# A change to a kernel

A Trainium2 kernel in Tile. Each change is traced through the code before it is run; then its result is given, and at the end why.

## The inputs

From the reference program:

~~~python
D_MODEL = 1024
BATCH = 1
SEQ = 256
DEPTH = 2
HEAD_DIM = 64
A_HEADS = 4
A_CONFIGS = ((128, 1), (512, 4), (2048, 16))
B_HEADS = 4
B_KV_HEADS = 2
B_WINDOW = 128
ROPE_THETA = 150000.0
C_HEADS = 8
C_KV_HEADS = 2
CMP_BLOCK = 32
CMP_STRIDE = 16
CMP_HIDDEN = 256
SEL_BLOCK = 64
SEL_TOPK = 16
C_WINDOW = 512
BLOCK = 128
REL_BUCKETS = 32
REL_MAX_DIST = 2048
D_FF = 4 * D_MODEL
MIX_WIDTH = (A_HEADS + B_HEADS + C_HEADS) * HEAD_DIM
DN_ALPHA = (2 * DEPTH) ** 0.25
DN_BETA = (8 * DEPTH) ** -0.25
LN_EPS = 1e-5
NEG = -1e30
FORCE = 1e4
IN_WIDTHS = (
    A_HEADS * HEAD_DIM, A_HEADS * HEAD_DIM, A_HEADS * HEAD_DIM,
    B_HEADS * HEAD_DIM, B_KV_HEADS * HEAD_DIM, B_KV_HEADS * HEAD_DIM,
    C_HEADS * HEAD_DIM,
    C_KV_HEADS * HEAD_DIM, C_KV_HEADS * HEAD_DIM,
    C_KV_HEADS * HEAD_DIM, C_KV_HEADS * HEAD_DIM,
    C_KV_HEADS * HEAD_DIM, C_KV_HEADS * HEAD_DIM,
    C_HEADS * 3,
)
N_IN = sum(IN_WIDTHS)
_drawn_inputs = setup_inputs
def setup_inputs(seed: int = 0) -> dict:
    key = jax.random.key(seed)
    ks = jax.random.split(key, 16)
    f32 = jnp.float32
    nrm = lambda k, shape, s: jax.random.normal(k, shape, f32) * s
    return {
        "x": nrm(ks[0], (BATCH, SEQ, D_MODEL), 1.0),
        "c": nrm(ks[1], (BATCH, D_MODEL), 1.0),
        "positions": jnp.broadcast_to(jnp.arange(SEQ, dtype=jnp.int32), (BATCH, SEQ)),
        "w_in": nrm(ks[2], (DEPTH, D_MODEL, N_IN), D_MODEL ** -0.5),
        "w_out": nrm(ks[3], (DEPTH, MIX_WIDTH, D_MODEL), DN_BETA * MIX_WIDTH ** -0.5),
        "rel_bias": nrm(ks[4], (REL_BUCKETS, A_HEADS + C_HEADS), 0.2),
        "sinks": nrm(ks[5], (DEPTH, B_HEADS), 1.0),
        "cmp_pos": nrm(ks[6], (DEPTH, 2, CMP_BLOCK, HEAD_DIM), 0.1),
        "cmp_w1": nrm(ks[7], (DEPTH, 2, CMP_BLOCK * HEAD_DIM, CMP_HIDDEN), (CMP_BLOCK * HEAD_DIM) ** -0.5),
        "cmp_w2": nrm(ks[8], (DEPTH, 2, CMP_HIDDEN, HEAD_DIM), CMP_HIDDEN ** -0.5),
        "mlp_w1": nrm(ks[9], (DEPTH, D_MODEL, D_FF), D_MODEL ** -0.5),
        "mlp_w2": nrm(ks[10], (DEPTH, D_FF, D_MODEL), DN_BETA * D_FF ** -0.5),
        "ada_w": nrm(ks[11], (DEPTH, D_MODEL, 6 * D_MODEL), 0.1 * D_MODEL ** -0.5),
        "ada_b": nrm(ks[12], (DEPTH, 6 * D_MODEL), 0.01),
        "ln_g": 1.0 + nrm(ks[13], (DEPTH, 2, D_MODEL), 0.02),
        "ln_b": nrm(ks[14], (DEPTH, 2, D_MODEL), 0.02),
    }
def setup_inputs(seed=0):
    import zlib
    import numpy as np
    out = dict(_drawn_inputs(seed))
    spreads = {}
    factors = {'rel_bias': 4.184, 'sinks': 8.0, 'cmp_pos': 5.082, 'ada_b': 4.644}
    for name, (base, spread) in spreads.items():
        noise = np.random.default_rng([zlib.crc32(name.encode()), seed]).standard_normal(out[name].shape)
        drawn = base * np.exp(spread * noise) if base else spread * noise
        out[name] = __import__('jax').numpy.asarray(drawn.astype(out[name].dtype))
    for name, factor in factors.items():
        out[name] = (out[name] * factor).astype(out[name].dtype)
    return out
~~~

## The kernel

This version passes the check below. Parts that the changes do not touch are left out, as marked.

~~~python
import math
from contextlib import ExitStack
import numpy as np
import concourse.bass as bass
import concourse.tile as tile
from concourse import mybir
from concourse._compat import with_exitstack
F32 = mybir.dt.float32
F32R = mybir.dt.float32r
I32 = mybir.dt.int32
AF = mybir.ActivationFunctionType
OP = mybir.AluOpType
AX = mybir.AxisListType
PSUM = bass.MemoryType.PSUM
DRAM = bass.MemoryType.DRAM
S, D, DEPTH, FF, N_IN = 256, 1024, 2, 4096, 2584
KC = D // 128
NCMP = 15
BIG = 1e30
LN_EPS = 1e-5
RT2 = math.sqrt(2.0)
GELU_C = math.sqrt(2.0 / math.pi)
NTOE = 384
SPARES = (('w', 'P', 'qk'), ('w', 'qk', 'P', 'mx'))
EARLY = 3
FO = (1, 3)
WARM = 8
TURN = 6
ORDER = ('kv0..21s4.3sa5.s.Acb.6.B7C..Ee', '.ts..q0412...ss3s.kva5cb.67AB.E..Ce')
GV = ('v', 'h', 'v', 'v', 'v')
START = ('', 'r', 'e', '', '', '', '', '', 'cbbpb')
GROUPS = ((0, 4, 0), (4, 8, 32))
_c = lambda o, n=64: list(range(o, o + n))
T_TILES = (
    [_c(1792, 128), _c(1920, 128), _c(2048, 128), _c(2304, 128)]
    + [_c(1280 + 64 * g) + _c(1280 + 64 * (g + 4)) for g in range(4)]
    + [_c(768 + 64 * t) + _c(768 + 64 * (t + 2)) for t in range(2)]
    + [_c(1024, 128), _c(0, 128), _c(128, 128), _c(256, 128), _c(384, 128)]
)
VC_COLS = _c(2176, 128) + _c(2432, 128) + _c(2560, 24)
VAB_COLS = _c(512, 256) + _c(1152, 128)
NVC, NVAB = len(VC_COLS), len(VAB_COLS)
_FIRST = [c for t in T_TILES[:10] for c in t] + VC_COLS
NFIRST = len(_FIRST)
_LATE = [("t10", 0, 8, T_TILES[10]), ("vab0", 0, 4, VAB_COLS), ("vab1", 4, 4, VAB_COLS),
         ("t11", 0, 8, T_TILES[11] + T_TILES[12]), ("t13", 0, 8, T_TILES[13] + T_TILES[14])]
CHUNKS = [[(f"k{k}", k, 1, _FIRST) for k in range(KC)] + _LATE,
          [("vc0", 0, 6, VC_COLS), ("vc1", 6, 2, VC_COLS)]
          + [(f"t{t}", 0, 8, T_TILES[t] + T_TILES[t + 1]) for t in (0, 2, 4, 6, 8)] + _LATE]
CHUNK_OFF = [{}, {}]
# ... lines 51 to 55 left out
W_IN_SIZE = _o
MIX_ROWS = ([r for g in range(4) for r in _c(512 + 64 * g) + _c(512 + 64 * (g + 4))]
            + [r for t in range(2) for r in _c(256 + 64 * t) + _c(256 + 64 * (t + 2))]
            + _c(0, 256))
ADA = {1: (1024, 1536, 0, 512), 2: (4096, 4608, 3072, 3584)}
GATE = {3: 2048, 4: 5120}
def _consts():
    i = np.arange(128)
    ident = np.eye(128, dtype=np.float32)
    swap64 = np.zeros((128, 128), np.float32)
    swap64[(i + 64) % 128, i] = 1.0
# ... lines 67 to 75 left out
    freq = (np.float32(150000.0) ** (-np.arange(half, dtype=np.float32) / half)).astype(np.float32)
    frq = freq[i % 32][:, None]
    sgn = np.where(i % 64 < 32, -1.0, 1.0).astype(np.float32)[:, None]
    mhalf = np.full((128, 1), -0.5, np.float32)
    sel = (i[:, None] % 32 == np.arange(32)[None, :]).astype(np.float32)
    vmask = (i[:, None] // 16 == np.arange(8)[None, :]).astype(np.float32)
    return np.concatenate([swap64, swap32, maskb, cmask, cval, frq, sgn, mhalf, sel, vmask, ident[::-1]], axis=1)
def _onehot():
    d = (NTOE - 1 - 127) - np.arange(NTOE) + 0
    d = 255 - np.arange(NTOE)
    dd = np.maximum(d, 1).astype(np.float32)
    large = 16 + (np.log(dd / 16) / math.log(2048 / 16) * 16).astype(np.int32)
    b = np.where(d < 16, np.maximum(d, 0), np.minimum(large, 31))
    out = np.zeros((33, 2, NTOE), np.float32)
# ... lines 90 to 97 left out
CO = dict(swap64=0, swap32=128, maskb=256, cmask=512, cval=544, frq=576, sgn=577, mhalf=578, sel=579, vmask=611, flip=619)
NCO = 747
P1 = dict(c=0, ab0=8, sel2=24, ident=26)
NP1 = 154
P2 = dict(ab=0, ln=48, pos=96, w2=160, sink=672)
NP2 = 680
@with_exitstack
def trunk_kernel(ctx: ExitStack, tc: tile.TileContext, a):
    nc = tc.nc
    pool = lambda name, bufs=1, **k: ctx.enter_context(tc.tile_pool(name=name, bufs=bufs, **k))
# ... lines 108 to 110 left out
    spl = pool("spl", 10)
    att = pool("att")
    sm = pool("sm", 3)
    ps = pool("ps", 2, space=PSUM)
    dr = pool("dr", space=DRAM)
    p1 = cst.tile([128, NP1], F32, name="p1")
    nc.sync.dma_start(p1, a["p1"])
    frs = cst.tile([128, 2], F32, name="frs")
    nc.sync.dma_start(frs, a["co"][:, CO["frq"]:CO["frq"] + 2])
    pi32 = att.tile([128, S], I32, name="pi32", tag="pTc", bufs=2)
    nc.sync.dma_start(pi32, bass.AP(tensor=a["positions"].tensor, offset=a["positions"].offset, ap=[[0, 128], [1, S]]))
    def rawload(src, n=2048):
        t = raw.tile([128, 2048], F32, name="raw", tag="raw")
        nc.sync.dma_start(t[:, :n], src)
        return t
    def flat(src, off, n):
        return bass.AP(tensor=src.tensor, offset=src.offset + off, ap=[[n, 128], [1, n]])
    co = cst.tile([128, NCO], F32, name="co")
    ident = p1[:, P1["ident"]:P1["ident"] + 128]
    sw64, sw32 = co[:, 0:128], co[:, 128:256]
    cc = lambda k, n: co[:, CO[k]:CO[k] + n]
    p2 = cst.tile([128, NP2], F32, name="p2")
    pp = lambda k, o, n: p2[:, P2[k] + o:P2[k] + o + n]
    se = cst.tile([128, 3, KC], F32, name="se")
    cT = p1[:, 0:KC]
    nc.scalar.activation(se[:, 0], cT, AF.Exp, scale=-1.0)
    nc.vector.tensor_scalar(se[:, 0], se[:, 0], 1.0, None, op0=OP.add)
    nc.vector.reciprocal(se[:, 1], se[:, 0])
    nc.vector.tensor_tensor(se[:, 2], cT, se[:, 1], op=OP.mult)
    silu = se[:, 2]
    nc.vector.tensor_scalar(p1[:, 8:24:2], p1[:, 8:24:2], 1.0, None, op0=OP.add)
    crep = cst.tile([128, KC, 32], F32, name="crep")
    nc.vector.tensor_copy(crep, se[:, 2][:, :, None].to_broadcast([128, KC, 32]))
    hT = big.tile([128, 2, KC, S], F32R, name="hT")
    ones = cst.tile([128, 32], F32, name="ones")
    nc.vector.memset(ones, 1.0)
    ROUND = {}
    def gemv_mm(gv, t, kc, j, cols, width, start, stop):
        return nc.tensor.matmul(gv[32 * j:32 * j + 32, :width], crep[:, kc, :], t[:, cols:cols + width],
                         start=start, stop=stop, tile_position=(0, 32 * j), skip_group_check=True)
    SPARE = dict(P=4, qk=3, mx=4, u2=11)
    def parts(t, n, eng=None, tag="w"):
        if tag == "w":
            hi, lo = (spl.tile([128, 1024], F32R, name=k, tag="w")[:, :n] for k in ("whi", "wlo"))
        else:
            m = 512 if tag == "u2" else 1024
            hi, lo = (att.tile([128, m], F32R, name=k, tag=tag, bufs=SPARE[tag])[:, :n] for k in ("whi", "wlo"))
        nc.scalar.activation(hi, t, AF.Copy)
        (eng or nc.vector).tensor_tensor(lo, t, hi.bitcast(F32), op=OP.subtract)
        return hi, lo
    def split(t, rows, n):
        out = []
        for piece in pieces(t, rows, n, out):
            piece()
        return out
    def wide(t, small=False):
        hs = [slice(0, 512), slice(512, 1024)]
        if small:
            return [[parts(t[:, i * 1024 + h * 512:i * 1024 + h * 512 + 512], 512, None, "u2") for h in range(2)]
                    for i in range(2)]
        return [[(hi[:, s], lo[:, s]) for s in hs] for hi, lo in split(t, 2, 1024)]
    def pieces(t, rows, n, out, step=None):
        step = step or 1024 // n
        def piece(i, k):
            def run(eng=None, tag="w"):
                hi, lo = parts(t[:, i * n:(i + k) * n], k * n, eng, tag)
                out.extend((hi[:, j * n:(j + 1) * n], lo[:, j * n:(j + 1) * n]) for j in range(k))
            return run
        return [piece(i, min(step, rows - i)) for i in range(0, rows, step)]
    def gemv(l, r, dve=None, early=0):
        gate = r in GATE
# ... lines 182 to 184 left out
        if both:
            acc = [spl.tile([128, D], F32, name="av", tag="w") for _ in range(2)]
        elif dve:
            acc = [att.tile([128, D], F32, name="qk", tag="qk", bufs=3) for _ in range(1 if gate else 2)]
        ahead = []
        for st in range(KC // nk):
# ... lines 191 to 195 left out
            for k in range(nk):
# ... lines 197 to 213 left out
                if kc == (KC // 2 if both else 0):
                    gv = ps.tile([128, 512], F32, name="gv", tag="pt")
# ... lines 216 to 218 left out
        if dve:
            if not both:
                gv = ps.tile([128, 512], F32, name="gv", tag="pt")
# ... lines 222 to 227 left out
        if gate:
# ... lines 229 to 233 left out
            gd = dr.tile([4, 256], F32, name=f"gd{l}{r}")
            nc.sync.dma_start(gd, rs[0:128:32, :256])
            G = big.tile([128, D], F32, name="G")
# ... lines 237 to 239 left out
        tp = ps.tile([128, 4, 128], F32, name="tp", tag="pt")
        for i in range(4):
            nc.tensor.transpose(tp[:, i, :], rs[:, i * 128:(i + 1) * 128], ident)
        md = sm.tile([128, 4, 4], F32, name="md")
# ... lines 244 to 246 left out
        sb = sm.tile([128, 2, 4, 2], F32, name="sb", bufs=3)
# ... lines 248 to 254 left out
    def filler(k):
        for _ in range(k):
            while fill:
                try:
                    next(fill[0])
                    break
                except StopIteration:
                    fill.pop(0)
    SUMS = []
    def first_h(kc):
        gv = ps.tile([128, 512], F32, name="gv", tag="pt")
        tp = gv[:, 256:512].rearrange("p (b t) -> p b t", b=2)
        t = rawload(a["ada0"][kc])
        if kc % 2 == 0:
            nc.sync.dma_start(x[:, :, kc * 128:kc * 128 + 256], a["x"][:, :, kc * 128:kc * 128 + 256])
        for k in range(KC):
            for s in range(2):
                j = 2 * (k % 2) + s
                end = gemv_mm(gv, t, k, j, (k * 2 + s) * 128, 128, k < 2, k >= KC - 2)
        rs = u2("rs")
        SUMS.append(nc.scalar.activation(rs[:, :128], gv[:, :128], AF.Copy).ins)
        yield end.ins
        for b in range(2):
            nc.tensor.transpose(tp[:, b], x[:, b, kc * 128:kc * 128 + 128], ident)
        nc.tensor.matmul(gv[:, 128:130], rs[:, :128], p1[:, 24:26], start=True, stop=True)
        md = sm.tile([128, 2], F32, name="md0")
        nc.vector.tensor_tensor(md, gv[:, 128:130], p1[:, 8 + 2 * kc:10 + 2 * kc], op=OP.add)
        nc.scalar.activation(hT[:, 0, kc], gv[:, 256:512], AF.Identity, bias=md[:, 1:2], scale=md[:, 0:1])
        h32 = u2("h32")[:, :S]
        nc.vector.tensor_scalar(h32, gv[:, 256:512], md[:, 0:1], md[:, 1:2], op0=OP.mult, op1=OP.add)
        nc.vector.tensor_tensor(hT[:, 1, kc], h32, hT[:, 0, kc].bitcast(F32), op=OP.subtract)
        yield
    def first_load(kc):
        off, _, n = CHUNK_OFF[0][f"k{kc}"]
        src = flat(a["w_in"][0], off, n)
        out = []
        for c, m in ((0, 768), (768, n - 768)):
            t = att.tile([128, 1024], F32, name="w0", tag="mx", bufs=4)
            out.append((t[:, :m], m))
            last = nc.sync.dma_start(t[:, :m], src[:, c:c + m])
        return out, last.ins
    def first_chunk(kc, ts, prs, vs):
        with tc.issue_after(SUMS[kc]):
            ws = [parts(t, m) for t, m in ts]
        for pr, o in enumerate(prs):
            hi, lo = ws[pr // 3]
            for i in range(2):
                c = slice((2 * pr % 6 + i) * 128, (2 * pr % 6 + i + 1) * 128)
                nc.tensor.matmul(o[:, i], hi[:, c], hT[:, 0, kc], start=kc == 0 and i == 0, stop=False,
                                 skip_group_check=True)
                nc.tensor.matmul(o[:, i], hi[:, c], hT[:, 1, kc], start=False, stop=False, skip_group_check=True)
                nc.tensor.matmul(o[:, i], lo[:, c], hT[:, 0, kc], start=False, stop=kc == KC - 1,
                                 skip_group_check=True)
            yield
        hi, lo = (w[:, 512:] for w in ws[1])
        for b, o in enumerate(vs):
            v_mm(o, b, kc, hi, lo)
        yield
    def wchunk(l, name):
        off, nk, n = CHUNK_OFF[l][name]
        t = rawload(flat(a["w_in"][l], off, nk * n), nk * n)
        return split(t, nk, n)
    def t_pair(w, n=2):
        o = ps.tile([128, n, S], F32, name="mm", tag="mm")
        for i in range(n):
            c = slice(i * 128, (i + 1) * 128)
            for kc in range(KC):
                hi, lo = w[kc]
                nc.tensor.matmul(o[:, i], hi[:, c], hT[:, 0, kc], start=kc == 0, stop=False, skip_group_check=True)
                nc.tensor.matmul(o[:, i], hi[:, c], hT[:, 1, kc], start=False, stop=False, skip_group_check=True)
                nc.tensor.matmul(o[:, i], lo[:, c], hT[:, 0, kc], start=False, stop=kc == KC - 1,
                                 skip_group_check=True)
        return o
    def t_pair2(w, dst):
        for i in range(2):
            o = ps.tile([128, 2, S], F32, name="mm2", tag="mm")
            c = slice(i * 128, (i + 1) * 128)
            for kc in range(KC):
                hi, lo = w[kc]
                nc.tensor.matmul(o, hi[:, c], hT[:, :, kc], start=kc == 0, stop=False, skip_group_check=True)
                nc.tensor.matmul(o[:, 0], lo[:, c], hT[:, 0, kc], start=False, stop=kc == KC - 1,
                                 skip_group_check=True)
            nc.scalar.activation(dst[:, i], o[:, 1], AF.Copy)
            nc.vector.tensor_tensor(dst[:, i], dst[:, i], o[:, 0], op=OP.add)
    def v_mm(o, b, kc, hi, lo):
        t = slice(b * 128, (b + 1) * 128)
        nc.tensor.matmul(o, hT[:, 0, kc, t], hi, start=kc == 0, stop=False)
        nc.tensor.matmul(o, hT[:, 0, kc, t], lo, start=False, stop=False)
        nc.tensor.matmul(o, hT[:, 1, kc, t], hi, start=False, stop=kc == KC - 1)
    def v_tile(ws, b, n):
        o = ps.tile([128, n], F32, name="mmv", tag="mm")
        t = slice(b * 128, (b + 1) * 128)
        for x_, w_ in ((0, 0), (1, 0), (0, 1)):
            for kc in range(KC):
                nc.tensor.matmul(o, hT[:, x_, kc, t], ws[kc][w_], start=kc == 0 and x_ + w_ == 0,
                                 stop=kc == KC - 1 and w_ == 1)
        return o
    class Norm:
        def __init__(self, b, halves, G, lnb):
            self.b, self.halves, self.G, self.lnb = b, halves, G, lnb
            self.st = sm.tile([128, 2, 6], F32, name="st")
        def half(self, h):
            self.times(h)
            self.sums(h)
            self.spread(h)
        def times(self, h):
            nc.vector.tensor_tensor(self.halves[h], self.halves[h], self.G[:, h * 512:(h + 1) * 512], op=OP.mult)
        def sums(self, h):
            s = slice(h * 512, (h + 1) * 512)
            nc.vector.scalar_tensor_tensor(self.halves[h], x[:, self.b, s], RT2, self.halves[h], op0=OP.mult, op1=OP.add)
        def spread(self, h):
            nc.vector.bn_stats(self.st[:, h], self.halves[h])
        def stats(self):
            mv = self.mv = sm.tile([128, 2], F32, name="mv")
            nc.vector.bn_aggr(mv, self.st)
            ve = self.ve = sm.tile([128, 4], F32, name="ve")
            nc.vector.tensor_scalar(ve[:, 0:1], mv[:, 1:2], LN_EPS, None, op0=OP.add)
            nc.vector.tensor_scalar(ve[:, 3:4], mv[:, 0:1], -1.0, None, op0=OP.mult)
            nc.gpsimd.tensor_tensor(ve[:, 1:2], ve[:, 0:1], cc("mhalf", 1), op=OP.pow)
        def scaled(self):
            mv, ve = self.mv, self.ve
            r = self.r = new_P().rearrange("p g k -> p (g k)")
            nc.scalar.activation(ve[:, 2:3], ve[:, 3:4], AF.Copy, scale=ve[:, 1:2])
            nc.scalar.activation(r[:, 512:], self.halves[1], AF.Identity, bias=ve[:, 2:3], scale=ve[:, 1:2])
            nc.vector.tensor_scalar(r[:, :512], self.halves[0], mv[:, 0:1], ve[:, 1:2], op0=OP.subtract, op1=OP.mult)
        def keep(self, eng):
            for i, op in enumerate((OP.mult, OP.add)):
                eng.tensor_tensor(x[:, self.b], (self.r, x[:, self.b])[i], self.lnb[:, i], op=op)
        def store(self):
            for h in range(2):
                s = slice(h * 512, (h + 1) * 512)
                nc.sync.dma_start(a["out"][0, self.b * 128:(self.b + 1) * 128, s], x[:, self.b, s])
    def load_ln(l, s):
        t = big.tile([128, 2, D], F32, name="lnb", bufs=1)
        for i, k in enumerate(("ln_g", "ln_b")):
            src = a[k]
            nc.sync.dma_start(t[:, i], bass.AP(tensor=src.tensor, offset=src.offset + (2 * l + s) * D,
                                               ap=[[0, 128], [1, D]]))
        return t
    class MakeH:
        def __init__(self, b, n, sb):
            self.t, self.n, self.sb = slice(b * 128, (b + 1) * 128), n, sb
            self.tp = [None, None]
        def turn(self, jj):
            tp = self.tp[jj] = ps.tile([128, 4, 128], F32, name="tp", tag="pt")
            for i in range(4):
                nc.tensor.transpose(tp[:, i, :], self.n.r[:, (jj * 4 + i) * 128:(jj * 4 + i + 1) * 128], ident)
        def modulate(self, jj):
            tp, sb = self.tp[jj], self.sb
            for i in range(4):
                s_, b_ = sb[:, 0, i, jj:jj + 1], sb[:, 1, i, jj:jj + 1]
                if jj:
                    nc.scalar.activation(tp[:, i], tp[:, i], AF.Identity, bias=b_, scale=s_)
                else:
                    nc.vector.tensor_scalar(tp[:, i], tp[:, i], s_, b_, op0=OP.mult, op1=OP.add)
        def high(self, jj):
            return nc.scalar.activation(hT[:, 0, jj * 4:jj * 4 + 4, self.t], self.tp[jj], AF.Copy)
        def low(self, jj):
            ks = slice(jj * 4, jj * 4 + 4)
            return nc.vector.tensor_tensor(hT[:, 1, ks, self.t], self.tp[jj], hT[:, 0, ks, self.t].bitcast(F32),
                                    op=OP.subtract)
    def transition(products, accs, G, lnb, rnd, weights, spare, work):
        N = [Norm(b, accs[b], G, lnb) for b in range(2)]
        H = [MakeH(b, N[b], ROUND[rnd]) for b in range(2)]
        E = mybir.EngineType
# ... lines 420 to 471 left out
    def last_norm(products, accs, G, lnb):
        N = [Norm(b, accs[b], G, lnb) for b in range(2)]
        E = mybir.EngineType
        def store(n, c0, c1):
            nc.sync.dma_start(a["out"][0, n.b * 128:(n.b + 1) * 128, c0:c1], x[:, n.b, c0:c1])
        def on_pool(n, c0, c1):
            for i, op in enumerate((OP.mult, OP.add)):
                nc.gpsimd.tensor_tensor(x[:, n.b, c0:c1], (n.r[:, c0:c1], x[:, n.b, c0:c1])[i], lnb[:, i, c0:c1], op=op)
            store(n, c0, c1)
        n, m = N
        m.st = sm.tile([128, 4, 6], F32, name="st4", bufs=1)
        with tc.manual_schedule(engines={E.DVE, E.Pool}):
# ... lines 484 to 500 left out
            A = new_P().rearrange("p g k -> p (g k)")[:, :512]
            nc.vector.scalar_tensor_tensor(A, x[:, 1, 512:], RT2, m.halves[1], op0=OP.mult, op1=OP.add)
            Q = [ps.tile([128, 256], F32, name="last", tag="mm") for _ in range(2)]
# ... lines 504 to 512 left out
            nc.scalar.activation(r, Q[1][:, 64:], AF.Identity, bias=m.ve[:, 3:4])
            nc.gpsimd.tensor_tensor(r, r, lnb[:, 0, 832:], op=OP.mult)
            nc.scalar.activation(r, r, AF.Copy, scale=m.ve[:, 1:2])
            nc.gpsimd.tensor_tensor(x[:, 1, 832:], r, lnb[:, 1, 832:], op=OP.add)
            cuts = ((0, 512, m.halves[0]), (512, 768, Q[0]), (768, 832, Q[1][:, :64]))
            for c0, c1, o in cuts:
# ... lines 519 to 523 left out
    bias = cst.tile([128, 12, 256], F32, name="bias")
    cosT = cst.tile([128, S], F32, name="cosT")
    sinT = cst.tile([128, S], F32, name="sinT")
    def bias_rows():
        oh = new_P().rearrange("p g k -> p (g k)")[:33, :2 * NTOE].rearrange("p (g n) -> p g n", g=2)
        nc.sync.dma_start(oh, a["oh"])
        rb = cst.tile([33, 64], F32, name="rb")
        nc.vector.memset(rb, 1.0)
        for h0, n, c in GROUPS:
            nc.sync.dma_start(rb[0:32, c:c + n], a["rel_bias"][:, h0:h0 + n])
        o = ps.tile([128, 512], F32, name="bt", tag="pt")
        for g, (h0, n, c) in enumerate(GROUPS):
            nc.tensor.matmul(o[c:c + 32, :NTOE], rb[:, c:c + 32], oh[:, g, :], start=True, stop=True,
                             tile_position=(0, c), skip_group_check=True)
        v = u2("bv")[:64, :NTOE]
        nc.vector.tensor_copy(v, o[:64, :NTOE])
        out = []
        for g, (h0, n, c) in enumerate(GROUPS):
            d = dr.tile([8, NTOE], F32, name=f"bd{g}")
            nc.gpsimd.dma_start(d[:n], v[c:c + n])
            out.append(d)
        return out
    def bias_tables(bd):
        for g, h0, n in ((1, 4, 4), (1, 8, 4), (0, 0, 4)):
            d = bd[g]
            nc.sync.dma_start(bias[:, h0:h0 + n],
                              bass.AP(tensor=d.tensor, offset=d.offset + (4 * NTOE if h0 == 8 else 0),
                                      ap=[[1, 128], [NTOE, n], [1, 256]]))
            yield
    def rope_tables():
        t = new_P()
        an, k, f = t[:, 0], t[:, 1], t[:, 2]
        nc.vector.tensor_copy(an, pi32)
        nc.vector.tensor_scalar(an, an, frs[:, 0:1], None, op0=OP.mult)
        magic = 1.5 * 2 ** 23
        nc.vector.tensor_scalar(k, an, 1.0 / (2 * math.pi), magic, op0=OP.mult, op1=OP.add)
        nc.vector.tensor_scalar(k, k, magic, None, op0=OP.subtract)
        c1 = 6.28125
        c2 = float(np.round((2 * math.pi - c1) * 2 ** 20) / 2 ** 20)
        c3 = 2 * math.pi - c1 - c2
        for c in (c1, c2, c3):
            nc.vector.scalar_tensor_tensor(an, k, -c, an, op0=OP.mult, op1=OP.add)
        nc.vector.scalar_tensor_tensor(f, an, -1.0, an, op0=OP.mult, op1=OP.max)
        nc.vector.tensor_scalar(f, f, -1.0, math.pi / 2, op0=OP.mult, op1=OP.add)
        nc.scalar.activation(cosT, f, AF.Sin)
        nc.vector.tensor_scalar(k, an, -1.0, math.pi, op0=OP.mult, op1=OP.add)
        nc.vector.tensor_tensor(f, an, k, op=OP.min)
        nc.vector.tensor_scalar(k, an, -1.0, -math.pi, op0=OP.mult, op1=OP.add)
        nc.vector.tensor_tensor(f, f, k, op=OP.max)
        nc.scalar.activation(sinT, f, AF.Sin)
        nc.vector.tensor_scalar(sinT, sinT, frs[:, 1:2], None, op0=OP.mult)
    def softmax_head(s, P, mask, init, negm, den):
        nc.vector.tensor_tensor_reduce(out=P, in0=s, in1=mask, scale=1.0, scalar=init,
                                       op0=OP.add, op1=OP.min, accum_out=negm)
        nc.scalar.activation(P, P, AF.Exp, bias=negm, scale=-1.0, accum_out=den)
    def scale_P(act, P, by):
        if act:
            nc.scalar.activation(P, P, AF.Copy, scale=by)
        else:
            nc.vector.tensor_scalar(P, P, by, None, op0=OP.mult)
    def transposed(P, kb):
        tp = ps.tile([128, 4, 128], F32, name="tp", tag="pt")
        for g in range(4):
            nc.tensor.transpose(tp[:, g, :], P[:, g, kb * 128:(kb + 1) * 128], ident)
        pT = u2("pT")
        nc.scalar.activation(pT, tp.rearrange("p g q -> p (g q)"), AF.Copy)
        return pT
    def u2(name):
        return att.tile([128, 512], F32, name=name, tag="u2", bufs=11)
    def new_P():
        return att.tile([128, 4, S], F32, name="P", tag="P", bufs=4)
    def mixed(MX, chunk, n, src, cnt):
        for i in range(0, cnt, 2):
            m = MX[(chunk + i) // 2]
            hi = m[:, 0, :, n * 128:(n + 1) * 128]
            lo = m[:, 1, :, n * 128:(n + 1) * 128]
            s3 = src[:, i:i + 2, ::-1]
            nc.scalar.activation(hi, s3, AF.Copy)
            nc.vector.tensor_tensor(lo, s3, hi.bitcast(F32), op=OP.subtract)
    def c_unit(C, n, g):
# ... lines 604 to 606 left out
        if n not in C.acc:
            C.acc[n] = ps.tile([128, 4, 128], F32, name="acc", tag="acc")
        P = new_P()
        sx = sm.tile([128, 3, 2, 2], F32, name="sxt")
        ss = [ps.tile([128, 2, nk], F32, name="s", tag="sc") for _ in range(2)]
        for kv in range(2):
            nc.tensor.matmul(ss[kv], C.q[g][hs[kv], qs], C.KK[hs[kv], :, :nk], start=True, stop=True)
        for kv in range(2):
            for br in range(2):
# ... lines 616 to 623 left out
        for kb in range(n + 1):
            pT = transposed(P, kb)
            for br in range(2):
                for kv in range(2):
                    i = 2 * br + kv
                    nc.tensor.matmul(C.acc[n][hs[kv], g], C.vc[:, kb, 64 * i:64 * i + 64],
                                     pT[:, 128 * i:128 * i + 128],
                                     start=g == 0 and br == 0 and kb == 0, stop=False, skip_group_check=True)
    def c_cmp(C, n):
        qs = slice(n * 128, (n + 1) * 128)
        sc = ps.tile([128, 4, 2, 16], F32, name="sc", tag="sc")
        for g in range(4):
            nc.tensor.matmul(sc[:, g], C.q[g][:, qs], KCT, start=True, stop=True)
        t = att.tile([128, 8, 16], F32, name="cs")
        bc = lambda v: v[:, None, :].to_broadcast([128, 8, NCMP])
# ... lines 639 to 642 left out
        sx = sm.tile([128, 3, 8], F32, name="sx")
# ... lines 644 to 655 left out
        tp = ps.tile([128, 4, 128], F32, name="tp", tag="pt")
        nc.tensor.transpose(tp[:, 0, :], PC.rearrange("p h c -> p (h c)"), ident)
        pTc = att.tile([128, 256], F32, name="pTc", tag="pTc", bufs=2)
        pTc = pTc[:, :128]
# ... lines 660 to 664 left out
    def attn_ab(n, which, q_of, k_of, vcols, vtok, MX, l):
        nk = 128 * (n + 1)
        qs = slice(n * 128, (n + 1) * 128)
        P = new_P()
        sx = sm.tile([128, 4, 4], F32, name="sxt2")
        for pr in range(2):
            s = ps.tile([128, 2, nk], F32, name="s", tag="sc")
# ... lines 672 to 688 left out
        acc = ps.tile([128, 2, 128], F32, name="acc2", tag="acc")
# ... lines 690 to 707 left out
    PC = cst.tile([128, 8, 16], F32, name="PC")
    nc.vector.memset(PC, 0.0)
    KCT = cst.tile([128, 2, 16], F32, name="KCT")
    nc.vector.memset(KCT, 0.0)
    nsink = [cst.tile([128, 4], F32, name=f"nsink{l}") for l in range(DEPTH)]
    def compress(l, ct, C):
        Fs = [u2("F").rearrange("p (c a b) -> p c a b", c=16, a=2) for _ in range(2)]
        v = att.tile([128, 4, 32], F32, name="u", bufs=1)
        for i, F in enumerate(Fs):
            nc.gpsimd.memset(F.rearrange("p c a b -> p (c a) b")[:, :, NCMP:], 0.0)
            sw = ps.tile([128, S], F32, name="sw", tag="pt")
# ... lines 719 to 730 left out
        for i, F in enumerate(Fs):
            o = ps.tile([128, S], F32, name="cp", tag="mm")
            for half in range(2):
                t = rawload(a["cmp_w1"][l, i, half])
                for c in range(8):
                    ch = half * 8 + c
                    j = ch % 4
                    nc.tensor.matmul(o[32 * j:32 * j + 32], F[:, ch].rearrange("p a b -> p (a b)"), t[:, c * 256:(c + 1) * 256],
                                     start=ch < 4, stop=ch >= 12, skip_group_check=True, tile_position=(0, 32 * j))
            pt = att.tile([128, S], F32, name="cpt", bufs=1)
            nc.scalar.activation(pt, o, AF.Copy)
            hid = ps.tile([128, 2, 32], F32, name="hid", tag="sc")
            for half in range(2):
                nc.tensor.matmul(hid[:, half], pt[:, half * 128:(half + 1) * 128], cc("sel", 32),
                                 start=True, stop=True)
            nc.vector.tensor_copy(v[:, 2 * i:2 * i + 2], hid)
            yield
        w = att.tile([128, 4, 32], F32, name="uw", bufs=1)
        nc.vector.tensor_tensor(w, v, v, op=OP.mult)
# ... lines 750 to 752 left out
        gK = att.tile([128, 2, 32], F32, name="gK", bufs=1)
        nc.vector.scalar_tensor_tensor(gK, w[:, 0:2], 1.0, v[:, 0:2], op0=OP.add, op1=OP.mult)
        gV = att.tile([128, 2, 4, 32], F32, name="gV", bufs=1)
# ... lines 756 to 759 left out
        o = ps.tile([128, 64], F32, name="cv", tag="sc")
        for kv in range(2):
            hs = slice(64 * kv, 64 * kv + 64)
            for half in range(2):
                nc.tensor.matmul(o[hs, :16], w2[:, 0, half], gK[:, half, 16 * kv:16 * kv + 16],
                                 start=half == 0, stop=half == 1, skip_group_check=True)
        for kv in range(2):
            hs = slice(64 * kv, 64 * kv + 64)
            nc.vector.tensor_scalar(KCT[hs, kv, :NCMP], o[hs, :NCMP], 0.5, None, op0=OP.mult)
        o = ps.tile([128, 64], F32, name="cv2", tag="sc")
        for half in range(2):
            nc.tensor.matmul(o, gV[:, half].rearrange("p g c -> p (g c)"), w2[:, 1, half],
                             start=half == 0, stop=half == 1)
        vcr = u2("vcr").rearrange("p (g k d) -> p g k d", g=4, k=2)
        nc.vector.scalar_tensor_tensor(vcr.rearrange("p g k d -> p (g k) d"), o[:, None, :].to_broadcast([128, 8, 64]),
                                       0.5, cc("vmask", 8)[:, :, None].to_broadcast([128, 8, 64]),
                                       op0=OP.mult, op1=OP.mult)
        C.vcr = vcr
        yield
    def turned(v):
        return v.rearrange("p g (n t) -> p g n t", n=2)[:, :, :, ::-1]
    def rope(o, n, scale, turn=False):
        t = u2("ct").rearrange("p (n t) -> p n t", n=2)[:, :n]
        nc.scalar.activation(t, o, AF.Copy, scale=scale)
        r = u2("rp").rearrange("p (n t) -> p n t", n=2)[:, :n]
        for i in range(n):
            w = slice(i, i + 1)
            sw = ps.tile([128, S], F32, name="sw", tag="pt")
            nc.tensor.matmul(sw, sw32, t[:, i], start=True, stop=True)
            nc.vector.tensor_tensor(turned(r[:, w]) if turn else r[:, w], *(
                v[:, None].rearrange("p g (n t) -> p g n t", n=2) if turn else v[:, None] for v in (sw, sinT)), op=OP.mult)
            nc.vector.tensor_tensor(t[:, i], t[:, i], cosT, op=OP.mult)
            if turn:
                rn = r[:, w].rearrange("p g (n t) -> p g n t", n=2)
                nc.vector.tensor_tensor(rn, rn, turned(t[:, w]), op=OP.add)
            else:
                nc.vector.tensor_tensor(r[:, i], r[:, i], t[:, i], op=OP.add)
        return r
    def qk():
        return att.tile([128, 4, S], F32, name="qk", tag="qk", bufs=3)
    QS = -0.125
    x = big.tile([128, 2, D], F32, name="x")
    warm = ps.tile([128, 512], F32, name="warm", tag="pt")
    for i in range(WARM):
        nc.tensor.matmul(warm[:, :128], ident, ident, start=True, stop=True)
    rope_tables()
    prs = [ps.tile([128, 2, S], F32, name="mm", tag=t)
           for t in ("pt", "sc", "sc", "mm", "mm")]
    vs = [ps.tile([128, NVC], F32, name="mmv", tag="acc") for _ in range(2)]
    btab = iter(())
    for kc in range(KC + 1):
        h = first_h(kc) if kc < KC else iter(())
        if kc == 0:
            next(h)
            w0, _ = first_load(0)
        if kc:
            ch = first_chunk(kc - 1, w0, prs, vs)
            end = next(h, None)
            if kc < KC:
                w0, loaded = first_load(kc)
            for _ in range(FO[1]):
                next(ch)
            if FO[0] and end:
                with tc.issue_after(end):
                    next(ch)
            next(h, None)
            next(h, None)
            for _ in ch:
                pass
        else:
            next(h)
        for j in START[kc]:
            if j == "r":
                btab = bias_tables(bias_rows())
            elif j == "e":
                nc.scalar.activation(se[:, 0], sinT[:, 0:KC], AF.Exp)
            else:
                with tc.issue_after(loaded):
                    if j == "c":
                        nc.sync.dma_start(co, a["co"])
                    elif j == "p":
                        nc.sync.dma_start(p2, a["p2"])
                    else:
                        next(btab)
    for l in range(DEPTH):
        nc.vector.tensor_scalar(nsink[l], pp("sink", 4 * l, 4), -1.0, None, op0=OP.mult)
    fill += [gemv(0, 3, GV[0]), gemv(0, 2, GV[1])]
    for l in range(DEPTH):
        C = type("C", (), {})()
        C.acc = {}
        vc = C.vc = u2("vc").rearrange("p (n t) -> p n t", n=2)
        gt = C.gt = att.tile([128, 2, 24], F32, name="gt")
        ge = att.tile([128, 2, 24], F32, name="ge")
        def vc_out(b, o):
            nc.scalar.activation(vc[:, b], o[:, :256], AF.Copy)
            nc.scalar.activation(ge[:, b], o[:, 256:], AF.Exp, scale=-1.0)
        def gates():
            o = ps.tile([128, 2, 24], F32, name="go", tag="pt")
            nc.tensor.matmul(o, cc("flip", 128), ge, start=True, stop=True)
            nc.vector.tensor_scalar(gt, o, 1.0, None, op0=OP.add)
            nc.vector.reciprocal(gt, gt)
        KK = C.KK = u2("KK").rearrange("p (n t) -> p n t", n=2)
        qC = qk()
        C.q = [qC[:, g] for g in range(4)]
        ct = u2("ct").rearrange("p (n t) -> p n t", n=2)
        vab = att.tile([128, 2, NVAB], F32, name="vab")
        B = {}
        def vab_out():
            ws = wchunk(l, "vab0") + wchunk(l, "vab1")
            for b in range(2):
                nc.scalar.activation(vab[:, b], v_tile(ws, b, NVAB), AF.Copy)
        def bk_out():
            B["k"] = rope(t_pair(wchunk(l, "t10"), 1), 1, 1.0)[:, 0]
        def q_out(i, o):
            nc.scalar.activation(turned(qC[:, 2 * i:2 * i + 2]), o.rearrange("p g (n t) -> p g n t", n=2), AF.Copy,
                                 scale=QS)
        def a_out(i):
            if i == 0:
                B["a"] = qk()
            o, dst = t_pair(wchunk(l, ("t11", "t13")[i])), B["a"][:, 2 * i:2 * i + 2]
            if i == 0:
                o, dst = o.rearrange("p g (n t) -> p g n t", n=2), turned(dst)
            nc.scalar.activation(dst, o, AF.Copy, scale=(QS, 1.0)[i])
        def b_unit(n):
            attn_ab(n, "b", lambda h: B["q"][64 * (h // 2):64 * (h // 2) + 64, h % 2],
                    lambda h: B["k"][64 * (h // 2):64 * (h // 2) + 64], 256, vab, MX, l)
        def a_unit(n):
            attn_ab(n, "a", lambda h: B["a"][64 * (h % 2):64 * (h % 2) + 64, h // 2],
                    lambda h: B["a"][64 * (h % 2):64 * (h % 2) + 64, 2 + h // 2], 0, vab, MX, l)
        MX = C.MX = [att.tile([128, 2, 2, S], F32R, name="mx", tag="mx", bufs=4) for _ in range(4)]
        if l == 0:
# ... lines 891 to 896 left out
            nc.scalar.activation(ct, prs[0], AF.Copy)
            B["q"] = rope(prs[4], 2, QS, True)
            cmp = compress(l, ct, C)
            next(cmp)
            step = lambda: next(cmp)
            jobs = dict(k=bk_out, v=vab_out, s=step, a=lambda: a_out(0), A=lambda: a_out(1))
        else:
            ws, wk, wq = [], [], []
            before = []
            for name, out in (("vc0", ws), ("vc1", ws), ("t2", wk), ("t4", wq)):
                off, nk, n = CHUNK_OFF[l][name]
                before += pieces(rawload(flat(a["w_in"][l], off, nk * n), nk * n), nk, n, out)
            def rows(w, dst, scale, step=1):
                def run(b):
                    t = u2("kr")[:, :256]
                    nc.scalar.activation(t, v_tile(w, b, 256), AF.Copy, scale=scale)
                    tp = ps.tile([128, 4, 128], F32, name="tp", tag="acc")
                    for i in range(2):
                        nc.tensor.transpose(tp[:, i], t[:, i * 128:(i + 1) * 128], ident)
                    return lambda: nc.scalar.activation(dst[:, :, b * 128:(b + 1) * 128][:, :, ::step], tp[:, :2], AF.Copy)
                return run
            end = finish((l, 1), before, SPARES[1], (lambda b: vc_out(b, v_tile(ws, b, NVC)), rows(wk, KK, 1.0),
                                                     rows(wq, qC[:, 0:2], QS, -1)))
            fill.append(gemv(1, 3, GV[2]))
# ... lines 921 to 924 left out
            with tc.issue_after(end[0]), tc.issue_after(end[1]):
                q_out(1, t_pair(wchunk(l, "t6")))
            def ct_out():
                nc.scalar.activation(ct, t_pair(wchunk(l, "t0")), AF.Copy)
            def bq_out():
                B["q"] = rope(t_pair(wchunk(l, "t8")), 2, QS, True)
            cmp = compress(l, ct, C)
            step = lambda: next(cmp)
            jobs = dict(t=ct_out, q=bq_out, k=bk_out, v=vab_out, s=step, a=lambda: a_out(0), A=lambda: a_out(1))
        for i in range(8):
# ... lines 935 to 945 left out
        accs = [[ps.tile([128, 512], F32, name="wo", tag=t) for _ in range(2)] for t in ("mm", "sc")]
        WO = []
        def wo(b, c, h):
            c2, k = divmod(c, 2)
            hi, lo = WO[c][h]
            mh, ml = MX[c2][:, 0, k, b * 128:(b + 1) * 128], MX[c2][:, 1, k, b * 128:(b + 1) * 128]
            o = accs[b][h]
            nc.tensor.matmul(o, mh, hi, start=c == 0, stop=False)
            nc.tensor.matmul(o, mh, lo, start=False, stop=False)
            nc.tensor.matmul(o, ml, hi, start=False, stop=c == 7)
# ... lines 956 to 961 left out
        NG = FF // 256
        W1, W2, FT = {}, {}, {}
        def w1_steps(g):
            W1[g] = []
            return pieces(rawload(a["mlp_w1"][l, g]), 8, 256, W1[g])
        def load_w1(g):
            for p in w1_steps(g):
                p()
        def new_f():
            return att.tile([128, 2, 2, S], F32R, name="mx", tag="mx", bufs=4)
        def m1_rows(g, b):
# ... lines 973 to 978 left out
            tp = ps.tile([128, 4, 128], F32, name="tp", tag="acc")
# ... lines 980 to 982 left out
            def parts_out():
                nc.scalar.activation(FT[g][:, 0, :, ts], tp[:, :2], AF.Copy)
                nc.vector.tensor_tensor(FT[g][:, 1, :, ts], tp[:, :2], FT[g][:, 0, :, ts].bitcast(F32), op=OP.subtract)
            return parts_out
        def m1(g):
            load_w1(g)
            f = FT[g] = new_f()
            rs = new_P().rearrange("p (a k) t -> p a k t", a=2)
            t_pair2(W1[g], rs[:, 0])
            nc.scalar.activation(rs[:, 0], rs[:, 0], AF.Relu)
            nc.scalar.activation(rs[:, 1], rs[:, 0], AF.Square)
            nc.scalar.activation(f[:, 0], rs[:, 1], AF.Copy)
            nc.vector.tensor_tensor(f[:, 1], rs[:, 1], f[:, 0].bitcast(F32), op=OP.subtract)
        def load_w2(g):
            W2[g] = wide(rawload(a["mlp_w2"][l, g]), g == NG - 3)
        def m2(g, i, b, h, apart=None, s=slice(0, 512), l=l):
            f = FT[g]
            t = slice(b * 128, (b + 1) * 128)
            o = accs[b][h] if apart is None else apart
            hi, lo = (w[:, s] for w in W2[g][i][h])
            ends = [(NG - 1, 1)] + ([(NG - 4, 1)] if (l, b, h) == (DEPTH - 1, 1, 1) else [])
            first, lastk = (g, i) == ((0, 0) if apart is None else (NG - 3, 0)), (g, i) in ends
            nc.tensor.matmul(o, f[:, 0, i, t], hi, start=first, stop=False)
            nc.tensor.matmul(o, f[:, 0, i, t], lo, start=False, stop=False)
            nc.tensor.matmul(o, f[:, 1, i, t], hi, start=False, stop=lastk)
        before = [p for g in range(EARLY) for p in w1_steps(g)]
# ... lines 1009 to 1015 left out
        accs = [[ps.tile([128, 512], F32, name="m2", tag=t) for _ in range(2)] for t in ("acc", "sc")]
# ... lines 1017 to 1074 left out
    p1 = [c.reshape(KC, 128).T, ab0.reshape(16, 128).T, sel2, np.eye(128, dtype=np.float32)]
# ... lines 1076 to 1089 left out
def kernel(**inputs):
# ... lines 1091 to 1094 left out
    for name, v in _layout(inputs).items():
        arrays[f"in_{name}_dram"] = v
        args[name] = nc.dram_tensor(f"in_{name}_dram", v.shape, mybir.dt.from_np(v.dtype), kind="ExternalInput").ap()
    args["out"] = nc.dram_tensor("out_0_dram", (1, S, D), F32, kind="ExternalOutput").ap()
# ... lines 1099 to 1103 left out
~~~

## The check

Each version is built for the chip and then run in the instruction-level simulator with its race detector on. The run must end, and the outputs must be finite and agree with the reference within bounds. A version can fail by a data race, a semaphore race, a deadlock, NaN or inf, wrong values, a read of memory that it has not written, or a refusal by the build. The simulator fills memory that was never written with NaN and refuses most reads of bytes that still belong to an earlier tile. Tile gives a tile its slot at its first write; tiles of one tag take their slots in the order in which the code first writes them, while other ready work may be reordered; a deadlock over slots is found when the kernel is built. The race detector takes semaphore waits and drains, with what follows from them, as order. Queue order serves between TensorE's matmuls and transposes, except in the row-tile case below; on another engine it does not order a compute instruction's write after an earlier compute instruction's read, whatever the distance. It also counts as data races, when nothing orders them, two engines on one PSUM bank and 32-partition quadrant, reads included; two matmuls from different row tiles of one tiling mode into one bank and quadrant; and two Pool instructions in which different Q7 cores both read or both write the same 16 partitions, the cores being counted from each operand's start partition. A wait on an engine's compute instruction covers its earlier compute instructions. Most reads of SBUF or PSUM bytes last written under another tensor's name are refused, padding included.

## Change 1, to the kernel above

~~~diff
--- before.py
+++ after.py
@@ -28,7 +28,8 @@
 TURN = 6
 ORDER = ('kv0..21s4.3sa5.s.Acb.6.B7C..Ee', '.ts..q0412...ss3s.kva5cb.67AB.E..Ce')
 GV = ('v', 'h', 'v', 'v', 'v')
-START = ('', 'r', 'e', '', '', '', '', '', 'cbbpb')
+START = ('o', 'r', 'e', '', '', '', '', '', 'cbbp')
+FILL = (1, 3)
 GROUPS = ((0, 4, 0), (4, 8, 32))
 _c = lambda o, n=64: list(range(o, o + n))
 T_TILES = (
@@ -114,11 +115,11 @@
     ps = pool("ps", 2, space=PSUM)
     dr = pool("dr", space=DRAM)
     p1 = cst.tile([128, NP1], F32, name="p1")
-    nc.sync.dma_start(p1, a["p1"])
+    nc.scalar.dma_start(p1, a["p1"])
+    pi32 = att.tile([128, S], I32, name="pi32", tag="pTc", bufs=2)
+    nc.gpsimd.dma_start(pi32[0:1], bass.AP(tensor=a["positions"].tensor, offset=a["positions"].offset, ap=[[S, 1], [1, S]]))
     frs = cst.tile([128, 2], F32, name="frs")
-    nc.sync.dma_start(frs, a["co"][:, CO["frq"]:CO["frq"] + 2])
-    pi32 = att.tile([128, S], I32, name="pi32", tag="pTc", bufs=2)
-    nc.sync.dma_start(pi32, bass.AP(tensor=a["positions"].tensor, offset=a["positions"].offset, ap=[[0, 128], [1, S]]))
+    nc.gpsimd.dma_start(frs, a["co"][:, CO["frq"]:CO["frq"] + 2])
     def rawload(src, n=2048):
         t = raw.tile([128, 2048], F32, name="raw", tag="raw")
         nc.sync.dma_start(t[:, :n], src)
@@ -550,11 +551,14 @@
                               bass.AP(tensor=d.tensor, offset=d.offset + (4 * NTOE if h0 == 8 else 0),
                                       ap=[[1, 128], [NTOE, n], [1, 256]]))
             yield
-    def rope_tables():
+    def rope_tables(o):
         t = new_P()
-        an, k, f = t[:, 0], t[:, 1], t[:, 2]
-        nc.vector.tensor_copy(an, pi32)
-        nc.vector.tensor_scalar(an, an, frs[:, 0:1], None, op0=OP.mult)
+        an, k, f, g = (t[:, i] for i in range(4))
+        row = u2("row")[0:1]
+        nc.vector.memset(row[:, S:S + 128], 1.0)
+        nc.vector.tensor_copy(row[:, :S], pi32[0:1])
+        nc.tensor.matmul(o, row[:, S:S + 128], row[:, :S], start=True, stop=True)
+        nc.vector.tensor_scalar(an, o, frs[:, 0:1], None, op0=OP.mult)
         magic = 1.5 * 2 ** 23
         nc.vector.tensor_scalar(k, an, 1.0 / (2 * math.pi), magic, op0=OP.mult, op1=OP.add)
         nc.vector.tensor_scalar(k, k, magic, None, op0=OP.subtract)
@@ -565,13 +569,15 @@
             nc.vector.scalar_tensor_tensor(an, k, -c, an, op0=OP.mult, op1=OP.add)
         nc.vector.scalar_tensor_tensor(f, an, -1.0, an, op0=OP.mult, op1=OP.max)
         nc.vector.tensor_scalar(f, f, -1.0, math.pi / 2, op0=OP.mult, op1=OP.add)
+        nc.vector.tensor_scalar(k, an, -1.0, math.pi, op0=OP.mult, op1=OP.add)
+        nc.vector.tensor_tensor(g, an, k, op=OP.min)
+        nc.vector.tensor_scalar(k, an, -1.0, -math.pi, op0=OP.mult, op1=OP.add)
+        nc.vector.tensor_tensor(g, g, k, op=OP.max)
+        yield
         nc.scalar.activation(cosT, f, AF.Sin)
-        nc.vector.tensor_scalar(k, an, -1.0, math.pi, op0=OP.mult, op1=OP.add)
-        nc.vector.tensor_tensor(f, an, k, op=OP.min)
-        nc.vector.tensor_scalar(k, an, -1.0, -math.pi, op0=OP.mult, op1=OP.add)
-        nc.vector.tensor_tensor(f, f, k, op=OP.max)
-        nc.scalar.activation(sinT, f, AF.Sin)
+        nc.scalar.activation(sinT, g, AF.Sin)
         nc.vector.tensor_scalar(sinT, sinT, frs[:, 1:2], None, op0=OP.mult)
+        yield
     def softmax_head(s, P, mask, init, negm, den):
         nc.vector.tensor_tensor_reduce(out=P, in0=s, in1=mask, scale=1.0, scalar=init,
                                        op0=OP.add, op1=OP.min, accum_out=negm)
@@ -800,9 +806,12 @@
     QS = -0.125
     x = big.tile([128, 2, D], F32, name="x")
     warm = ps.tile([128, 512], F32, name="warm", tag="pt")
-    for i in range(WARM):
-        nc.tensor.matmul(warm[:, :128], ident, ident, start=True, stop=True)
-    rope_tables()
+    def warm_up(n):
+        for i in range(n):
+            nc.tensor.matmul(warm[:, :128], ident, ident, start=True, stop=True)
+    warm_up(WARM)
+    rt = rope_tables(warm[:, 256:512])
+    next(rt)
     prs = [ps.tile([128, 2, S], F32, name="mm", tag=t)
            for t in ("pt", "sc", "sc", "mm", "mm")]
     vs = [ps.tile([128, NVC], F32, name="mmv", tag="acc") for _ in range(2)]
@@ -811,6 +820,7 @@
         h = first_h(kc) if kc < KC else iter(())
         if kc == 0:
             next(h)
+            warm_up(FILL[0])
             w0, _ = first_load(0)
         if kc:
             ch = first_chunk(kc - 1, w0, prs, vs)
@@ -828,8 +838,11 @@
                 pass
         else:
             next(h)
+            warm_up(FILL[1])
         for j in START[kc]:
-            if j == "r":
+            if j == "o":
+                next(rt)
+            elif j == "r":
                 btab = bias_tables(bias_rows())
             elif j == "e":
                 nc.scalar.activation(se[:, 0], sinT[:, 0:KC], AF.Exp)
@@ -841,6 +854,7 @@
                         nc.sync.dma_start(p2, a["p2"])
                     else:
                         next(btab)
+    EARLY_W = {"t10": wchunk(0, "t10"), "vab0": wchunk(0, "vab0")}
     for l in range(DEPTH):
         nc.vector.tensor_scalar(nsink[l], pp("sink", 4 * l, 4), -1.0, None, op0=OP.mult)
     fill += [gemv(0, 3, GV[0]), gemv(0, 2, GV[1])]
@@ -865,11 +879,11 @@
         vab = att.tile([128, 2, NVAB], F32, name="vab")
         B = {}
         def vab_out():
-            ws = wchunk(l, "vab0") + wchunk(l, "vab1")
+            ws = (EARLY_W.pop("vab0", None) or wchunk(l, "vab0")) + wchunk(l, "vab1")
             for b in range(2):
                 nc.scalar.activation(vab[:, b], v_tile(ws, b, NVAB), AF.Copy)
         def bk_out():
-            B["k"] = rope(t_pair(wchunk(l, "t10"), 1), 1, 1.0)[:, 0]
+            B["k"] = rope(t_pair(EARLY_W.pop("t10", None) or wchunk(l, "t10"), 1), 1, 1.0)[:, 0]
         def q_out(i, o):
             nc.scalar.activation(turned(qC[:, 2 * i:2 * i + 2]), o.rearrange("p g (n t) -> p g n t", n=2), AF.Copy,
                                  scale=QS)
~~~

### Trace

1. The hunks, in order.
- START: entry 0 gains `o`; the last entry goes from `cbbpb` to `cbbp`; FILL = (1, 3) is new.
- Loads: p1 moves to the ACT queue. pi32 (tag pTc) and frs move to the Pool queue, and pi32 is written on partition 0 only.
- rope_tables(o): now a generator with a `row` tile (tag u2), a matmul into `o` (PSUM) and a fourth slice g of the P tile. The two Sin activations come after a yield.
- warm_up(n): `warm` (tag pt) is reused, with `warm[:, 256:512]` as `o`. `next(rt)` follows.
- Main loop: warm_up(1) after the first `next(h)`, warm_up(3) after the second, and the job `o`.
- EARLY_W: t10 and vab0 are loaded and split before the layer loop (pools raw and spl), then popped in vab_out and bk_out.

2. Loads. `pi32[0:1]` gets 256 int32 through `[[S, 1], [1, S]]`, one row on each side, with no cast. The remaining printed reader is `row[:, :S], pi32[0:1]`, which stays on partition 0. frs is [128, 2] and fully loaded. Is a DMA from ACT or Pool legal here? The Trainium skill (DMA: Bandwidth & Descriptors) lists plain copies on both paths. Tile supplies the waits before `ident`, `cT` and frs are read. Closed.

3. The row product. `row` is u2 [128, 512] cut to one partition. The memset writes columns 256..383 and the copy writes 0..255. The matmul takes stationary [1, 128] and moving [1, 256], both on partition 0, and gives [128, 256]. Every byte it reads has been written. The values are 1.0 times integers up to 255, one term per sum, so the positions stay exact. `o` covers bytes 1024..2047 of one 2 KiB bank and does not cross it. The next reader is `tensor_scalar(an, o, frs[:, 0:1]...)` on VectorE, with one PSUM tensor and an SBUF scalar, which is legal.

4. Does a later warm_up spoil `o`? Its matmul writes columns 0..127 with start=True. By the Trainium skill's PSUM page that clears bits over the bank and leaves the data alone. `o` is a finished single product, so cleared bits cost nothing. VectorE's read of `o` and the later TensorE writes share a bank, but they belong to one tile, and Tile orders same-bank pairs of two engines. Are there row-tile trouble pairs? The K=1 product and the K=128 product both start at row 0, so neither is a different row tile of one tiling mode. Closed.

5. Slots of tag pt (2). First writes run: warm in slot A, gv of kc=0 in slot B, then warm again (1 and 3 matmuls, no new slot). At kc=1 the gv of `first_h(1)` needs a slot. warm's last access, in warm_up(3), comes earlier in the code and depends only on ident and on the read of `o`. That read needs only the small loads. prs[0] is first written by first_chunk(0), after gv of kc=0 has been fully used. No cycle.

6. The rope arithmetic. f is finished as pi/2 minus |an|. g takes min(an, pi - an), then max with -pi - an. k is rewritten between uses on VectorE, where Tile tracks the dependencies. The split into f and g only stops f from being overwritten. t has four slices and all are used. `next(rt)` runs twice against two yields. cosT and sinT are written at kc=0 by `o`, before job `e` at kc=2 reads sinT and before any rope call. Tag P has 4 slots and only bias_rows takes one nearby. Closed.

7. EARLY_W. t10 has nk=8, n=128: one piece of 1024, two `w` tiles. vab0 has nk=4, n=384: step 2, two pieces of 768, four `w` tiles. Held together: 6 of 10. ORDER[0] begins `kv`. Job k uses t10's pair; job v then adds vab1's four to vab0's four, making 8 of 10. The fill generators are only created before that, not advanced in printed lines. The raw sizes are 1024 and 1536 columns, both within 2048. `pop(..., None) or wchunk` sees a non-empty list at l=0 and None at l=1. Both names exist in `_LATE`. No slot cycle appears.

8. START's last entry. bias_tables loops over `((1, 4, 4), (1, 8, 4), (0, 0, 4))` and yields after each DMA, so each `next(btab)` issues one. The call `bias_tables(bias_rows())` issues none of them by itself. Before the change, c, b, b, p, b gives three calls: heads 4..7, 8..11 and 0..3. After it, kc=8 runs c, b, b, p, which is two calls: bias[:, 4:8] and bias[:, 8:12]. No other START entry holds `b`.

9. Is the third step taken elsewhere? The printed uses of btab are `iter(())`, the assignment at `r`, and `next(btab)`. No hunk adds a call. In ORDER the letters b and B sit among the attention jobs, beside b_unit and a_unit, and the digits, c and C match the other units. The printed jobs dict holds only k, v, s, a, A (plus t and q for layer 1). Lines 891 to 896 and 935 to 945 are left out, so a drain there cannot be excluded, but no printed line shows one. The initial `iter(())` is the only hint towards one.

10. Who reads bias[:, 0:4]? GROUPS gives heads 0..3 to rel_bias columns 0..3, the four A heads, and `bias` is [128, 12, 256] with h0=0 for them. attn_ab is partly left out, but a_unit needs the relative bias of these heads, and softmax_head adds `in1=mask` to the scores. `bias` lives in cst, and the only printed write is the DMA in bias_tables. Without the third step, 4 x 256 floats per partition are never written, so the A units at both layers would read unwritten bytes. The simulator fills these with NaN, and the unwritten read would be the first event.

11. Weighing. Steps 2 to 7 close: the bank sharing of `warm` is ordered by Tile, and the early splits fit in 10 slots. Step 8 is a deterministic loss of one DMA on every schedule, unless an unseen line drains btab. The forecast is a read of never-written bias rows for the A heads.

Verdict before the run: it reads memory that it has not written, or goes out of bounds (chance of passing: 22 in 100).

### Result

The version read memory that it had not written, or went out of bounds.

~~~text
RuntimeError: Attempt to read data for sbuf tensor bias_97 (id: 15) accessed memory that's uninitialized
~~~

## Trying a fix

Steps 8 to 10 found it: `bias_97` is likely the cst tile `bias`, left without its heads 0 to 3 because `cbbp` advances `btab` twice. The repair must take the third step before the attention units; after `EARLY_W`, it keeps the DMA deferred.

~~~diff
--- before.py
+++ after.py
@@ -856,4 +856,6 @@
                         next(btab)
     EARLY_W = {"t10": wchunk(0, "t10"), "vab0": wchunk(0, "vab0")}
+    for _ in btab:
+        pass
     for l in range(DEPTH):
         nc.vector.tensor_scalar(nsink[l], pp("sink", 4 * l, 4), -1.0, None, op0=OP.mult)
~~~

The drain issues exactly the one remaining DMA, from `bd0` into `bias[:, 0:4]`, before any attention unit is traced, and Tile makes its readers wait. It takes no slot in SBUF or PSUM, and the failing version already passed the build with its early splits. What remains is a second fault behind the unwritten read, such as a race later in the run; the slot counts and the row product give no sign of one. Chance of passing: 90 in 100.

The patched version passed the check.

The run confirms the cause as far as it reaches: with the third step of `btab` taken, the check passes; the patched version was not run on a chip. The patch cures the fault and gives up no printed part of the change. Restoring the last `b` in START would issue the same DMA, but that was not run. The only instruction that the patch adds is the DMA into `bias[:, 0:4]`, so the pass ties `bias_97` to the tile `bias` and to that slice. Which line reads it rests partly on left-out lines. The early splits passed only with the other hunks.

## Why change 1 failed

The rule comes from the check: most reads of bytes that nothing wrote are refused. A generator's step that is never taken issues nothing, and Tile can order only a DMA that the code issues. Before the change the three `b` letters of `'cbbpb'` protected the table.

On a chip, not run here, the A scores would likely take whatever those SBUF bytes held, on every schedule.

The trace in hindsight. Step 8 decided it, by counting the `b` jobs against the yields, and step 10 named the part left unwritten. Both hold.

Step 9 could not exclude a drain of `btab` in left-out lines. The result shows that none filled those bytes before the read. Step 10 took the reader from the partly left-out `attn_ab`, and the message leaves that likely. The patched version keeps the `warm` product, the reused PSUM bank and the early splits, and passes, which bears out steps 2 to 7 for the simulator only. No second fault showed.

To carry over. When a change shortens a schedule string whose letters advance a generator, count the `next` calls against the yields, and find which slice of the destination the dropped step alone wrote.
